# A change to a kernel

A Trainium2 kernel in raw Bass. Each change is traced through the code before it is run; then its result is given, and at the end why.

## The inputs

From the reference program:

~~~python
D_MODEL = 1024
BATCH = 1
SEQ = 256
DEPTH = 2
N_MIXERS = 2
N_POOL_LAYERS = (DEPTH + 1) // 2
N_ATTN_LAYERS = DEPTH // 2
POOL_WINDOWS = (2, 4, 8, 16)
N_POOL_GROUPS = len(POOL_WINDOWS)
POOL_GROUP_DIM = D_MODEL // N_POOL_GROUPS
HEAD_DIM = 64
N_Q_HEADS = D_MODEL // HEAD_DIM
N_KV_HEADS = 4
GQA_GROUP = N_Q_HEADS // N_KV_HEADS
WINDOW = 128
BLOCK = 128
ROPE_THETA = 500000.0
ROT_DIM = HEAD_DIM // 4
D_FF = 2816
LN_EPS = 1e-5
DEEPNORM_ALPHA = (2 * DEPTH) ** 0.25
DEEPNORM_BETA = (8 * DEPTH) ** -0.25
NEG_INF = -1e30
kernel_name = "hybrid_pool_swa_sink_macaron_deepnorm"
_drawn_inputs = setup_inputs
def setup_inputs(seed: int = 0) -> dict:
    key = jax.random.key(seed)
    ks = jax.random.split(key, 16)
    f32 = jnp.float32
    D, F = D_MODEL, D_FF
    QKV = (N_Q_HEADS + 2 * N_KV_HEADS) * HEAD_DIM
    x = jax.random.normal(ks[0], (BATCH, SEQ, D), f32)
    offs = jax.random.randint(ks[1], (BATCH, 1), 0, 1024, dtype=jnp.int32)
    positions = jnp.arange(SEQ, dtype=jnp.int32)[None, :] + offs
    ln_g = 1.0 + 0.02 * jax.random.normal(ks[2], (DEPTH, 3, D), f32)
    ln_b = 0.02 * jax.random.normal(ks[3], (DEPTH, 3, D), f32)
    ffn_w_gate = jax.random.normal(ks[4], (DEPTH, 2, D, F), f32) * D ** -0.5
    ffn_w_up = jax.random.normal(ks[5], (DEPTH, 2, D, F), f32) * D ** -0.5
    ffn_w_down = jax.random.normal(ks[6], (DEPTH, 2, F, D), f32) * (F ** -0.5 * DEEPNORM_BETA)
    pool_w = jax.random.normal(ks[7], (N_POOL_LAYERS, N_POOL_GROUPS, POOL_GROUP_DIM, POOL_GROUP_DIM), f32) * (POOL_GROUP_DIM ** -0.5 * DEEPNORM_BETA)
    pool_b = 0.01 * jax.random.normal(ks[8], (N_POOL_LAYERS, D), f32)
    pool_scale = 1.0 + 0.1 * jax.random.normal(ks[9], (N_POOL_LAYERS, D), f32)
    attn_w_qkv = jax.random.normal(ks[10], (N_ATTN_LAYERS, D, QKV), f32) * D ** -0.5
    attn_b_qkv = 0.01 * jax.random.normal(ks[11], (N_ATTN_LAYERS, QKV), f32)
    attn_sinks = 0.5 * jax.random.normal(ks[12], (N_ATTN_LAYERS, N_Q_HEADS), f32)
    attn_w_o = jax.random.normal(ks[13], (N_ATTN_LAYERS, N_Q_HEADS * HEAD_DIM, D), f32) * ((N_Q_HEADS * HEAD_DIM) ** -0.5 * DEEPNORM_BETA)
    attn_b_o = 0.01 * jax.random.normal(ks[14], (N_ATTN_LAYERS, D), f32)
    return {"x": x, "positions": positions, "ln_g": ln_g, "ln_b": ln_b,
            "ffn_w_gate": ffn_w_gate, "ffn_w_up": ffn_w_up, "ffn_w_down": ffn_w_down,
            "pool_w": pool_w, "pool_b": pool_b, "pool_scale": pool_scale,
            "attn_w_qkv": attn_w_qkv, "attn_b_qkv": attn_b_qkv, "attn_sinks": attn_sinks,
            "attn_w_o": attn_w_o, "attn_b_o": attn_b_o}
def setup_inputs(seed=0):
    import zlib
    import numpy as np
    out = dict(_drawn_inputs(seed))
    spreads = {}
    factors = {'pool_b': 8.0, 'attn_b_qkv': 8.0, 'attn_sinks': 8.0, 'attn_b_o': 8.0}
    for name, (base, spread) in spreads.items():
        noise = np.random.default_rng([zlib.crc32(name.encode()), seed]).standard_normal(out[name].shape)
        drawn = base * np.exp(spread * noise) if base else spread * noise
        out[name] = __import__('jax').numpy.asarray(drawn.astype(out[name].dtype))
    for name, factor in factors.items():
        out[name] = (out[name] * factor).astype(out[name].dtype)
    return out
~~~

## The kernel

This version passes the check below. Parts that the changes do not touch are left out, as marked.

~~~python
import math
from contextlib import ExitStack
import numpy as np
import concourse.bass as bass
from concourse import mybir
P = 128
D = 1024
S = 256
F = 2816
KT = D // P
TT = S // P
UNITS = F // P
FFNS = 4
HD = 64
# ... lines 15 to 19 left out
WINDOWS = (2, 4, 8, 16)
GC = D // len(WINDOWS)
ALPHA = 4.0 ** 0.25
# ... lines 23 to 27 left out
POOL_UNITS = 2
# ... lines 29 to 35 left out
D_POOL = UNITS
D_WO = 3 * UNITS + POOL_UNITS
X0 = [g - RAW_UNITS for g in G0]
X_QKV = G_QKV - RAW_UNITS
EXTRA = 2
G_SLOTS = 3
D_SLOTS = 4
T_EVENT = {1: 1, 2: 2, 3: 3, 4: 4}
FFN_NORM = [0, 2, 3, 5]
FFN_EVENT = [0, 1, 2, 4]
QKV_EVENT = 3
def trunk_kernel(nc, x, positions, ln_g, ln_b, w_gate, w_up, w_down, pool_w, pool_b, pool_scale,
# ... lines 48 to 54 left out
    with ExitStack() as ctx:
        def sb(name, shape, dt=f32):
            return ctx.enter_context(nc.sbuf_tensor(name, shape, dt))
        def sem(name):
            return ctx.enter_context(nc.semaphore(name))
        raw_g = sb("raw_g", [P, 2, 2, 2048])
        raw_d = sb("raw_d", [P, 2, 2, 1024])
        g_hi = sb("g_hi", [P, G_SLOTS, 2048], f32r)
        g_lo = sb("g_lo", [P, G_SLOTS, 2048], f32r)
        d_hi = sb("d_hi", [P, D_SLOTS, 1024], f32r)
        d_lo = sb("d_lo", [P, D_SLOTS, 1024], f32r)
        xT = sb("xT", [P, KT, 2, S], f32r)
        xT_hi, xT_lo = xT[:, :, 0, :], xT[:, :, 1, :]
        hT_hi = sb("hT_hi", [P, D_SLOTS, S], f32r)
        hT_lo = sb("hT_lo", [P, D_SLOTS, S], f32r)
        xn = sb("xn", [P, TT, D])
        q_sb = sb("q_sb", [P, TT, 512])
        kx = sb("kx", [P, 1024 + 256 + P])
# ... lines 73 to 75 left out
        gb = sb("gb", [P, 2, D])
        aux = sb("aux", [P, 1536])
        cst = sb("cst", [P, 4, P])
        stats = sb("stats", [P, 2, 6])
        mv = sb("mv", [P, 2, 2])
        rstd = sb("rstd", [P, 2, 2])
        mhalf = sb("mhalf", [P, 1])
# ... lines 83 to 87 left out
        sm = sb("sm", [P, 2, 6, 4])
        vd = sb("vd", [P, TT, NKV, HD])
        qT = sb("qT", [P, KT, S])
# ... lines 91 to 96 stand in the diff
        sc = [gu[:, :, :, :].rearrange("p u a s -> p (u a s)")[:, 0:4 * (P + 1)].rearrange("p (h j) -> p h j", h=4),
              hf_sink[:, :].rearrange("p (h j) -> p h j", h=4)]
        pT0 = kx[:, 0:512].rearrange("p (h q) -> p h q", h=4)
        pT1 = gb[:, 1, :].rearrange("p (b h q) -> p b h q", b=2, h=4)
        ps = ctx.enter_context(nc.psum_tensor("ps", [P, 8, 512], f32))
        ACC = [[ps[:, 2 * t + h, :] for h in range(2)] for t in range(TT)]
        WORK = 4
        g_in = [sem("g_in0"), sem("g_in1")]
        unit0_in = [sem("unit0_gate_in"), sem("unit0_up_in"), sem("unit0_down_in")]
        d_in = [sem("d_in0"), sem("d_in1")]
        g_hi_done = sem("g_hi_done")
# ... lines 108 to 114 stand in the diff
        gu_done = sem("gate_up_read")
        silu_done = sem("silu_done")
        hf_done = sem("hf_done")
        h_hi_done = sem("h_hi_done")
        h_lo_done = sem("h_lo_done")
        acc_done = sem("acc_done")
# ... lines 121 to 123 left out
        xn_done = sem("xn_done")
        tr_done = sem("tr_done")
        xf_lo_done = sem("xf_lo_done")
        xf_up_done = sem("xf_up_done")
        x_hi_done = sem("x_hi_done")
# ... lines 129 to 136 stand in the diff
        scale_in = sem("ln_scale_in")
        offset_in = sem("ln_offset_in")
        aux_in = sem("aux_in")
        b_o_in = sem("b_o_in")
# ... lines 141 to 149 left out
        qkv_done = sem("qkv_done")
        qkv_sb = sem("qkv_sb")
        dup_done = sem("dup_done")
        qkT_ps = sem("qkT_ps")
        qkT_done = sem("qkT_done")
# ... lines 155 to 163 left out
        oT_ps = sem("oT_ps")
        oT_hi_done = sem("oT_hi_done")
# ... lines 166 to 172 stand in the diff
        def raw_unit(G, half):
            c = raw_g[:, (G // 2) % 2, half, :].rearrange("p (k f) -> p k f", k=KT)
            return c[:, :, (G % 2) * P:(G % 2 + 1) * P]
        def raw_qkv(G, half):
            return raw_g[:, (G // 2) % 2, G % 2, half * 1024:(half + 1) * 1024].rearrange("p (k f) -> p k f", k=KT)
        def g_slot(f, u):
            if f is None:
                return (0, EXTRA, 1, 0, 1, 0)[u]
            if f > 0 and u == 1:
                return EXTRA
            return (u == 0) * (f > 1) if f > 0 and u < 2 else (u - 1) % 2 if f == 1 else u % 2
        def next_splits(f, u, it):
# ... lines 185 to 192 stand in the diff
            return ps[:, WORK + 2 + t, :].rearrange("p (u m f) -> p u m f", u=2, m=2)
        def g_half(buf, slot, half):
            return buf[:, slot, half * 1024:(half + 1) * 1024].rearrange("p (k f) -> p k f", k=KT)
        def split_unit(f, u):
            return (X_QKV + u, G_QKV + u, raw_qkv) if f is None else (X0[f] + u, G0[f] + u, raw_unit)
# ... lines 198 to 206 left out
        def _(sp):
# ... lines 208 to 213 left out
            def load_gate_up(f, c, it=0):
                C = G0[f] // 2 + c
                if f == 0 and c == 2:
                    sp.wait_ge(g_used, RAW_UNITS)
                elif f > 0 or c > 2:
                    sp.wait_ge(g_lo_done, 2 * (X0[f] + 2 * c - 2) + 8 * it)
                dst = raw_g[:, C % 2, :, :].rearrange("p m (k f) -> p m k f", k=KT)
                for m, w in enumerate((gate_v, up_v)):
# ... lines 222 to 232 stand in the diff
            first = raw_g[:, 0, :, :].rearrange("p m (k f) -> p m k f", k=KT)
            for t in range(TT):
                sp.dma_start(xn[:, t, :], x[0, t * P:(t + 1) * P, :]).then_inc(x_in[t], 16)
                sp.dma_start(first[:, t, :, 0:P], (gate_v, up_v)[t][0, :, :, 0:P]).then_inc(unit0_in[t], 16)
            for m, w in enumerate((gate_v, up_v)):
                sp.dma_start(first[:, m, :, P:2 * P], w[0, :, :, P:2 * P]).then_inc(g_in[0], 16)
            sp.dma_start(raw_d[:, 0, 0, :], down_v[0, :, 0, :]).then_inc(unit0_in[2], 16)
            load_gate_up(0, 1)
            for h in range(2):
                sp.dma_start(raw_d[:, 0, 1, 512 * h:512 * (h + 1)], down_v[0, :, 1, 512 * h:512 * (h + 1)]).then_inc(d_in[0], 16)
# ... lines 243 to 249 stand in the diff
                load_gate_up(f, 2)
                load_down(f, 2)
                with sp.Fori(0, (UNITS // 2 - 3) // 2) as it:
# ... lines 253 to 257 left out
                if f == 2:
                    for i, j in enumerate((2, 0, 1)):
                        C = G_QKV // 2 + i
                        sp.wait_ge(g_lo_done, 2 * (X_QKV - 2 + 2 * i))
                        for m in range(2):
                            sp.dma_start(raw_g[:, C % 2, m, :].rearrange("p (k c) -> p k c", k=4),
                                         qkv_v[:, 4 * m:4 * m + 4, 512 * j:512 * (j + 1)]).then_inc(g_in[C % 2], 16)
                        if i < 2:
# ... lines 266 to 271 stand in the diff
                    sp.dma_start(out[0, t * P:(t + 1) * P, 512 * h:512 * (h + 1)], xn[:, t, 512 * h:512 * (h + 1)]).then_inc(out_done, 16)
            sp.wait_ge(out_done, 64)
        @block.gpsimd
        def _(gp):
            for j in range(HALF):
                gp.memset(invf[:, j:j + 1], float(np.float32(THETA) ** np.float32(-2.0 * j / ROT)))
            gp.memset(mhalf[:, :], -0.5).then_inc(consts, 1)
            gp.wait_ge(g_used, 4)
            gp.dma_start(band[:, :, :], bands.rearrange("g p c -> p g c")).then_inc(band_in, 16)
# ... lines 281 to 289 stand in the diff
                    gp.wait_ge(small_in, 32)
                    gp.wait_ge(h_lo_done, 3 * UNITS)
                elif i > 1:
# ... lines 293 to 319 stand in the diff
            def duplicate(t):
                act.wait_ge(qkv_sb, t + 1)
                act.activation(kd[:, t, :, 1, :], kd[:, t, :, 0, :], ACT.Copy).then_inc(dup_done, 1)
            def transposed(c, t):
                act.wait_ge(qkT_ps, 2 * c + t + 1)
                bank = ps[:, (2 if c == 2 else WORK + 2) + t, :].rearrange("p (a s) -> p a s", a=4)
                if c == 0:
                    act.activation(kT[:, :, t * P:(t + 1) * P], bank, ACT.Copy).then_inc(qkT_done, 1)
                else:
                    act.activation(qT[:, 4 * c - 4:4 * c, t * P:(t + 1) * P], bank, ACT.Copy, scale=SCALE).then_inc(qkT_done, 1)
# ... lines 330 to 345 left out
            def o_hi(i):
                g, n = TASKS[i]
                act.wait_ge(oT_ps, i + 1)
                act.activation(xT_hi[:, 2 * g:2 * g + 2, n * P:(n + 1) * P], ps[:, WORK + 3, 0:2 * P].rearrange("p (a q) -> p a q", a=2),
                               ACT.Copy).then_inc(oT_hi_done, 1)
# ... lines 351 to 355 left out
            wo_split(1)
            g_split(None, 4)
            transposed(0, 0)
# ... lines 359 to 364 stand in the diff
            for i in range(len(TASKS)):
                if i >= 1:
                    o_hi(i - 1)
# ... lines 368 to 385 stand in the diff
                X, G, src = split_unit(f, u)
                if halves[0] == 0:
                    act.wait_ge(g_in[(G // 2) % 2], 32 * (G // 4 + 1) + 32 * it)
                    if f is None:
                        after(act, g_used, G_QKV + (-1, 0, 0, 1, 3, 4)[u])
                    elif f == 0:
                        after(act, g_used, 0 if u < 4 else G - 1 + 4 * it)
                    else:
                        after(act, g_used, G0[f] + (-1, 0, 0, 2)[u] if u < 4 else G - 1 + 4 * it)
                for half in halves:
                    act.activation(g_half(g_hi, g_slot(f, u), half), src(G, half), ACT.Copy).then_inc(g_hi_done, 1)
            def d_split(E, it=0):
                if E == 0:
                    act.wait_ge(unit0_in[2], 16)
                else:
                    act.wait_ge(d_in[(E // 2) % 2], 32 * (E // 4 + 1) + 32 * it)
                after(act, d_used, E - D_SLOTS + 1 + 4 * it)
                act.activation(d_hi[:, E % D_SLOTS, :], raw_d[:, (E // 2) % 2, E % 2, :], ACT.Copy).then_inc(d_hi_done, 1)
# ... lines 404 to 418 left out
            def unit(f, u, it=0):
                ahead = next_splits(f, u, it)
# ... lines 421 to 427 left out
                else:
                    silu_of(f, u, it)
                    for a in ahead[0:1]:
                        g_split(*a)
                h_hi_of(f, u, it)
                if f == 0 and u == 0:
# ... lines 434 to 441 stand in the diff
            def first_units(f):
                d_split(D0[f])
                d_split(D0[f] + 1)
# ... lines 445 to 448 left out
                act.activation(hT_hi[:, slot:slot + 2, :], hT_bank(), ACT.Copy).then_inc(h_hi_done, 2)
# ... lines 450 to 476 left out
            for f in range(FFNS):
# ... lines 478 to 487 left out
                with act.Fori(0, (UNITS - 6) // 4) as it:
                    for u in range(4, 8):
                        unit(f, u, it)
# ... lines 491 to 504 stand in the diff
                if f == 2:
                    channel_major(QKV_EVENT)
                    attention_act(act, g_split, d_split)
                    enter(3)
        def rotary_tables(dve, link):
# ... lines 510 to 512 left out
            for i in range(4):
                grid = 2.0 ** (9 + 11 * i)
                part = math.floor(turn * grid) / grid if i < 3 else float(np.float32(turn))
# ... lines 516 to 536 left out
        def attention_dve(dve, link, g_split, d_split, residual_bias):
# ... lines 538 to 563 left out
            def scores(i):
                g, n = TASKS[i]
                s = sc[i % 2]
                if n == 0:
                    dve.wait_ge(s_done, i + 1)
                    after(dve, pT_ps, i - 1)
                    ins = dve.tensor_tensor(s[:, :, 0:P], two_banks[:, :, 0:P], cst[:, 1:2, :].to_broadcast([P, 4, P]), ALU.add)
                else:
                    dve.wait_ge(diag_done, g + 1)
                    ins = dve.copy_predicated(s[:, :, 0:P], cst[:, 2:3, :].bitcast(i32).to_broadcast([P, 4, P]), two_banks[:, :, 0:P])
                ins.then_inc(s_sb, 1)
                dve.wait_ge(s_sb, i + 1)
                dve.wait_ge(sink_in, i + 1)
                dve.tensor_reduce(sm[:, i % 2, 1, :], s[:, :, :], axis=AX.X, op=ALU.max, negate=True).then_inc(m_done, 1)
            def probabilities(i):
                st = sm[:, i % 2]
                dve.wait_ge(e_done, i + 1)
                link(dve.reciprocal(st[:, 0, :], st[:, 3, :]))
                dve.tensor_tensor(sc[i % 2][:, :, 0:P], sc[i % 2][:, :, 0:P], st[:, 0, :].rearrange("p (h a) -> p h a", a=1).to_broadcast([P, 4, P]), ALU.mult).then_inc(p_done, 1)
# ... lines 583 to 596 left out
            dve.wait_ge(aux_in, 48)
# ... lines 598 to 602 left out
            chunk(0, 1)
            g_split(None, 3)
            d_split(D_WO)
# ... lines 606 to 633 stand in the diff
            def note(ins):
                count[0] += 1
                ins.then_inc(order, 1)
                return count[0]
            def link(ins):
                dve.wait_ge(order, note(ins))
            def g_split(f, u, it=0, halves=(0, 1)):
                X, G, src = split_unit(f, u)
                for half in halves:
# ... lines 643 to 649 stand in the diff
                both = ps[:, WORK + 2 * (u % 2):WORK + 2 * (u % 2) + 2, :]
                dve.tensor_tensor(gu[:, u % 2, :, :], both[:, :, 0:S], gu[:, u % 2, :, :], ALU.add).then_inc(gu_done, 1)
            def h_of(f, u, it=0):
                dve.wait_ge(silu_done, UNITS * f + u + 1 + 4 * it)
                up = unit_bank(u, 1)[:, 0:S] if u in DIRECT else gu[:, u % 2, 1, :]
                dve.tensor_tensor(hf[:, u % 2, :], gu[:, u % 2, 0, :], up, ALU.mult).then_inc(hf_done, 1)
            def h_lo_of(f, u, it=0):
                dve.wait_ge(h_hi_done, UNITS * f + u + 1 + 4 * it)
                slot = (D0[f] + u) % D_SLOTS
                dve.tensor_tensor(hT_lo[:, slot, :], hf[:, u % 2, :], hT_hi[:, slot, :].bitcast(f32), ALU.subtract).then_inc(h_lo_done, 1)
            def unit(f, u, it=0):
                ahead = next_splits(f, u, it)
# ... lines 662 to 668 left out
                else:
                    h_of(f, u, it)
                    for a in ahead[0:1]:
                        g_split(*a)
                h_lo_of(f, u, it)
                if f == 0 and u == 0:
# ... lines 675 to 682 stand in the diff
                                  tokens_bank(t)[:, :, 1, :], ALU.mult).then_inc(hf_done, 1)
            def first_units(f):
                d_split(D0[f])
# ... lines 686 to 688 left out
                dve.wait_ge(h_hi_done, UNITS * f + 2)
                slot = D0[f] % D_SLOTS
                dve.tensor_tensor(hT_lo[:, slot:slot + 2, :], hT_bank(), hT_hi[:, slot:slot + 2, :].bitcast(f32), ALU.subtract).then_inc(h_lo_done, 2)
                g_split(f, 3, halves=(1,))
                d_split(D0[f] + 2)
            def enter(f):
# ... lines 695 to 698 left out
                g_split(f, RAW_UNITS)
            HALVES = [slice(512 * h, 512 * (h + 1)) for h in range(2)]
# ... lines 701 to 708 stand in the diff
                    residual_sum(n, t, h)
                    last = dve.bn_stats(stats[:, h, :], xn[:, t, HALVES[h]])
# ... lines 711 to 713 left out
                link(dve.bn_aggr(mv[:, t, :], stats[:, :, :].rearrange("p a b -> p (a b)")))
                dve.tensor_scalar(rstd[:, t, 0:1], mv[:, t, 1:2], EPS / ALPHA ** 2, None, ALU.add).then_inc(stat_done, 1)
            def centre(n, t):
# ... lines 717 to 731 stand in the diff
                    variance(n, t)
                    if t == 1 and between:
# ... lines 734 to 742 left out
            def residual_bias(t, bias):
                dve.scalar_tensor_tensor(xn[:, t, :], bias, 1.0 / ALPHA, xn[:, t, :], ALU.mult, ALU.add).then_inc(res_done, 1)
# ... lines 745 to 749 left out
            for f in range(FFNS):
# ... lines 751 to 754 left out
                for u in range(2 if f > 0 else 0, 4):
                    unit(f, u)
                    if f == 0 and u == 2:
                        rotary_tables(dve, link)
                with dve.Fori(0, (UNITS - 6) // 4) as it:
# ... lines 760 to 785 stand in the diff
                elif f == 2:
                    layer_norm(3, between=lambda: x_lo(QKV_EVENT, 0))
                    x_lo(QKV_EVENT, 1)
                    attention_dve(dve, link, g_split, d_split, residual_bias)
# ... lines 790 to 827 stand in the diff
            def qkv(c, half, t, used=False, part=None, d_counted=False):
                X, slot = X_QKV + 2 * c + half, g_slot(None, 2 * c + half)
                bank = ps[:, (2 * c + t) % 4, :]
                tok = slice(t * P, (t + 1) * P)
                if part != 1:
                    if c == 0:
                        pe.wait_ge(x_hi_done, 4 * e + 2 * t + half + 1)
                    if c == 2 and half == 0:
                        pe.wait_ge(qkv_sb, t + 1)
                    for j in range(4):
                        if t == 0 and j % 2 == 0:
                            pe.wait_ge(g_lo_done, 2 * X + j // 2 + 1)
                        w_hi, w_lo = (b[:, slot, 512 * j:512 * (j + 1)] for b in (g_hi, g_lo))
# ... lines 841 to 852 left out
            def to_channels(c, t, used=False):
                if c == 0:
                    pe.wait_ge(dup_done, t + 1)
                    pe.wait_ge(x_lo_done, 4 * e + 4)
                else:
                    pe.wait_ge(qkv_sb, 2 * c + t + 1)
                    if c == 1:
                        pe.wait_ge(qkT_done, t + 1)
                for j in range(4):
                    src = kd[:, t, j, :, :].rearrange("p e d -> p (e d)") if c == 0 else q_sb[:, t, P * j:P * (j + 1)]
                    last = pe.transpose(ps[:, (2 if c == 2 else WORK + 2) + t, P * j:P * (j + 1)], src, ident)
                    if j == 0 and used:
                        last.then_inc(g_used, 1)
                last.then_inc(qkT_ps, 1)
            def scores(i):
# ... lines 868 to 875 stand in the diff
                        rows = slice(HD * e, HD * (e + 1))
                        last = pe.matmul(two_banks[:, 2 * e + a, 0:(n + 1) * P], qT[rows, 2 * g + a, n * P:(n + 1) * P],
                                         kT[rows, g, 0:(n + 1) * P], start=True, stop=True)
                last.then_inc(s_done, 1)
            def probs_T(i):
                if i == 0:
                    pe.wait_ge(qkT_done, 3)
                pe.wait_ge(p_done, i + 1)
                for h in range(4):
                    last = pe.transpose(ps[:, WORK + 2, P * h:P * (h + 1)], sc[i % 2][:, h, 0:P], ident)
                last.then_inc(pT_ps, 1)
            def values(i):
# ... lines 888 to 900 left out
            def wo(k, ts=(0, 1), hs=(0, 1)):
                if ts[0] == 0:
                    pe.wait_ge(oT_lo_done, 2 * (k // 2) + (2 if ts[-1] == 1 else 1))
                    if k == 0:
                        pe.wait_ge(qkT_done, 6)
                else:
                    pe.wait_ge(oT_lo_done, 2 * (k // 2) + 2)
                down(D_WO + k, xT_hi[:, k, :], xT_lo[:, k, :], ts, k == 0, k == WO_UNITS - 1, hs=hs)
# ... lines 909 to 917 left out
            qkv(1, 0, 1).then_inc(g_used, 1)
            qkv(1, 1, 0).then_inc(qkv_done, 1)
            to_channels(0, 0)
            qkv(1, 1, 1).then_inc(qkv_done, 1)
            to_channels(0, 1, used=True)
            to_channels(1, 0)
            qkv(2, 0, 0)
            scores(0)
# ... lines 926 to 942 stand in the diff
                    wo(5, (0,))
                else:
                    wo(4, (1,))
# ... lines 946 to 953 left out
        def _(pe):
            ident = cst[:, 0, :]
            def three(out_, l_hi, l_lo, r_hi, r_lo, start, stop):
                pe.matmul(out_, l_hi, r_hi, start=start, stop=False)
                pe.matmul(out_, l_hi, r_lo, start=False, stop=False)
                return pe.matmul(out_, l_lo, r_hi, start=False, stop=stop)
# ... lines 960 to 1000 left out
            def gate_up(f, u, it=0, ms=(0, 1)):
# ... lines 1002 to 1004 left out
                for m in ms:
                    for k in range(KT):
                        w_hi, w_lo = g_half(g_hi, slot, m)[:, k, :], g_half(g_lo, slot, m)[:, k, :]
                        bank = unit_bank(u, m)
                        if u in DIRECT:
                            last = three(bank[:, 0:S], w_hi, w_lo, xT_hi[:, k, :], xT_lo[:, k, :], k == 0, k == KT - 1)
# ... lines 1011 to 1013 left out
                        last = pe.matmul(bank[:, S:2 * S], w_lo, xT_hi[:, k, :], start=False, stop=False)
                        if k > 0:
                            last = pe.matmul(bank, w_hi, xT[:, k, :, :], start=False, stop=k == KT - 1)
                if ms[-1] == 1:
# ... lines 1018 to 1024 stand in the diff
                        tok = slice(t * P, (t + 1) * P)
                        last = three(ACC[t][h], l_hi[:, tok], l_lo[:, tok], w_hi, w_lo, first, final)
                        if final:
                            last.then_inc(acc_done, 1)
                if not final and ts[-1] == TT - 1 and hs[-1] == 1:
                    last.then_inc(d_used, 1)
            def ffn_down(f, u, ts=(0, 1), it=0, hs=(0, 1)):
                if ts[0] == 0:
                    pe.wait_ge(h_lo_done, UNITS * f + u + 1 + 4 * it)
                if u == 0:
                    pe.wait_ge(x_lo_done, 4 * FFN_EVENT[f] + 4)
                E = D0[f] + u
# ... lines 1037 to 1047 left out
            for f in range(FFNS):
# ... lines 1049 to 1082 left out
                    for u in (last_u + 2, last_u + 3):
                        ffn_down(f, u, (0,), hs=(h,))
                for h in range(2):
# ... lines 1086 to 1092 stand in the diff
        "attn_w_qkv", "attn_b_qkv", "attn_sinks", "attn_w_o", "attn_b_o"]
def pool_bands():
    full = np.zeros((4, S, S), np.float64)
# ... lines 1096 to 1119 left out
~~~

## The check

Each version is built for the chip and then run in the instruction-level simulator with its race detector on. The run must end, and the outputs must be finite and agree with the reference within bounds. A version can fail by a data race, a semaphore race, a deadlock, NaN or inf, wrong values, a read of memory that it has not written, or a refusal by the build. The simulator fills memory that was never written with NaN and refuses most reads of bytes that still belong to an earlier tile.

## Change 1, to the kernel above

~~~diff
--- before.py
+++ after.py
@@ -91,6 +91,7 @@
         kT = sb("kT", [P, NKV, S])
         band = qT[:, :, :].rearrange("p k s -> p (k s)")[:, 0:4 * 384].rearrange("p (g c) -> p g c", g=4)
         xf = qT[:, :, :].rearrange("p k s -> p (k s)").rearrange("p (t k s) -> p t k s", t=TT, k=KT)
+        uT = [v.rearrange("p (k s) -> p k s", k=KT) for v in (q_sb[:, :, :].rearrange("p t c -> p (t c)"), kT[:, :, :].rearrange("p g s -> p (g s)"))]
         pool_s = q_sb[:, :, :].rearrange("p t c -> p (t c)")
         pool_bs = kT[:, :, :].rearrange("p g s -> p (g s)")
         kd = kx[:, 0:1024].rearrange("p (t g e d) -> p t g e d", t=TT, g=NKV, e=2)
@@ -108,7 +109,8 @@
         g_lo_done = sem("g_lo_done")
         d_hi_done = sem("d_hi_done")
         d_lo_done = sem("d_lo_done")
-        d_scaled = sem("d_scaled")
+        d_scaled = sem("pool_weights_scaled")
+        bias_done = sem("pool_bias_done")
         g_used = sem("g_used")
         d_used = sem("d_used")
         low_done = sem("gate_up_low_read")
@@ -129,8 +131,7 @@
         x_lo_done = sem("x_lo_done")
         res_done = sem("res_done")
         u_done = sem("u_done")
-        u_hi_done = sem("u_hi_done")
-        u_lo_done = sem("u_lo_done")
+        u_sb = sem("u_sb")
         x_in = [sem("x_in0"), sem("x_in1")]
         small_in = sem("small_in")
         band_in = sem("band_in")
@@ -166,7 +167,16 @@
         oT_lo_done = sem("oT_lo_done")
         y_done = sem("y_done")
         out_done = sem("out_done")
+        WO_AT = ((), (), (2,), (), (3, 4), (5,), (6, 7), ())
         TASKS = [(g, n) for g in range(NKV) for n in range(TT)]
+        def ln_scale(n):
+            return aux[:, 0:D] if n == 1 else gb[:, 0, :]
+        def ln_offset(n):
+            return kx[:, 0:D] if n == 1 else aux[:, 0:D] if n == 4 else gb[:, 1, :]
+        def d_count(E):
+            return E - (POOL_UNITS if E > D_POOL else 0)
+        def pool_raw(j):
+            return raw_d[:, (D_POOL // 2) % 2, j, :]
         def after(eng, s, value):
             if not isinstance(value, int) or value > 0:
                 eng.wait_ge(s, value)
@@ -185,8 +195,10 @@
             if 1 <= u < UNITS - 2:
                 return [(f, u + 2, it)]
             if f in (1, 2) and u == UNITS - 2:
-                return [(f + 1 if f == 1 else None, v, 0) for v in range(2)]
+                return [next_first(f, 0)]
             return []
+        def next_first(f, u):
+            return (f + 1 if f != 2 else None, u)
         def hT_bank():
             return ACC[0][0].rearrange("p (u s) -> p u s", u=2)
         def tokens_bank(t):
@@ -222,11 +234,13 @@
                     sp.dma_start(dst[:, m], w[f, :, :, bass.ds(2 * P * c + 4 * P * it, 2 * P)]).then_inc(g_in[C % 2], 16)
             def load_down(f, c, it=0):
                 E = D0[f] // 2 + c
-                after(sp, d_lo_done, 2 * (E - 1) + 4 * it)
+                after(sp, d_lo_done, d_count(2 * (E - 1)) + 4 * it)
+                if E == D_POOL // 2 + 2:
+                    sp.wait_ge(acc_done, 8)
                 for m in range(2):
                     sp.dma_start(raw_d[:, E % 2, m, :], down_v[f, :, bass.ds(2 * c + m + 4 * it, 1), :].rearrange("p a d -> p (a d)")).then_inc(d_in[E % 2], 16)
             def load_d(E, srcs):
-                after(sp, d_lo_done, 2 * (E - 1))
+                after(sp, d_lo_done, d_count(2 * (E - 1)))
                 for m, src in enumerate(srcs):
                     dst = raw_d[:, E % 2, m, :]
                     sp.dma_start(dst.rearrange("p (g d) -> p g d", g=4) if len(src.shape) == 3 else dst, src).then_inc(d_in[E % 2], 16)
@@ -243,7 +257,7 @@
             load_down(0, 1)
             for f in range(FFNS):
                 if f > 0:
-                    for c in range(2):
+                    for c in range(1 if f == 3 else 0, 2):
                         load_gate_up(f, c)
                     for c in range(2):
                         load_down(f, c)
@@ -266,6 +280,8 @@
                             load_d(D_WO // 2 + i, [wo_v[:, 2 * i + m] for m in range(2)])
                     for i in range(2, 4):
                         load_d(D_WO // 2 + i, [wo_v[:, 2 * i + m] for m in range(2)])
+                        if i == 2:
+                            load_gate_up(3, 0)
             for t in range(TT):
                 for h in range(2):
                     sp.wait_ge(y_done, 2 * t + h + 1)
@@ -281,9 +297,28 @@
             gp.dma_start(pool_s, pool_scale[0:1, :].to_broadcast([P, D])).then_inc(aux_in, 16)
             gp.dma_start(pool_bs, pool_b[0:1, :].to_broadcast([P, D])).then_inc(aux_in, 16)
             def load_scale(n):
-                gp.dma_start(gb[:, 0, :], ln_g[n // 3, n % 3:n % 3 + 1, :].to_broadcast([P, D])).then_inc(scale_in, 16)
+                gp.dma_start(ln_scale(n), ln_g[n // 3, n % 3:n % 3 + 1, :].to_broadcast([P, D])).then_inc(scale_in, 16)
             def load_offset(n):
-                gp.dma_start(gb[:, 1, :], ln_b[n // 3, n % 3:n % 3 + 1, :].to_broadcast([P, D])).then_inc(offset_in, 16)
+                gp.dma_start(ln_offset(n), ln_b[n // 3, n % 3:n % 3 + 1, :].to_broadcast([P, D])).then_inc(offset_in, 16)
+            def low_half(f, u, half):
+                X, G, src = split_unit(f, u)
+                gp.wait_ge(g_hi_done, 2 * X + half + 1)
+                gp.wait_ge(g_lo_done, 2 * X + half)
+                gp.tensor_tensor(g_half(g_lo, g_slot(f, u), half), src(G, half), g_half(g_hi, g_slot(f, u), half).bitcast(f32),
+                                 ALU.subtract).then_inc(g_lo_done, 1)
+            def attention_pool():
+                gp.dma_start(gb[:, 0, :], b_o[0:1, :].to_broadcast([P, D])).then_inc(b_o_in, 16)
+                sink(0)
+                sink(1)
+                gp.wait_ge(res_done, 2)
+                load_scale(4)
+                for i in range(2, len(TASKS)):
+                    if i == 4:
+                        gp.wait_ge(qkv_sb, 6)
+                        load_offset(4)
+                    sink(i)
+                for half in range(2):
+                    low_half(3, 1, half)
             def sink(i):
                 g = TASKS[i][0]
                 if i == 0:
@@ -293,27 +328,40 @@
                     gp.wait_ge(e_done, i - 1)
                 gp.tensor_copy(sc[i % 2][:, :, P].rearrange("p (e a) -> p e a", e=2),
                                sinkb[:, 4 * g:4 * g + 4].rearrange("p (a e) -> p e a", e=2)).then_inc(sink_in, 1)
+            load_scale(0)
+            load_offset(0)
+            gp.wait_ge(aux_in, 32)
+            gp.tensor_tensor(pool_bs, pool_bs, pool_s, ALU.mult).then_inc(bias_done, 1)
+            gp.wait_ge(bias_done, 1)
+            gp.tensor_scalar(pool_bs, pool_bs, 1.0 / ALPHA, None, ALU.mult).then_inc(bias_done, 1)
+            gp.wait_ge(bias_done, 2)
+            gp.wait_ge(offset_in, 16)
+            gp.tensor_tensor(ln_offset(0), ln_offset(0), pool_bs, ALU.add).then_inc(bias_done, 1)
+            gp.wait_ge(scale_in, 16)
+            load_scale(1)
+            load_offset(1)
+            gp.wait_ge(d_in[(D_POOL // 2) % 2], 32 * (D_POOL // 4 + 1))
+            for j in range(POOL_UNITS):
+                gp.tensor_tensor(pool_raw(j), pool_raw(j), pool_s, ALU.mult).then_inc(d_scaled, 1)
             for n in range(6):
                 if n > 0:
                     gp.wait_ge(xn_done, 4 * n)
-                if n != 4:
-                    load_scale(n)
-                    load_offset(n)
-                else:
-                    gp.dma_start(gb[:, 0, :], b_o[0:1, :].to_broadcast([P, D])).then_inc(b_o_in, 16)
-                    sink(0)
-                    sink(1)
-                    gp.wait_ge(res_done, 4)
-                    load_scale(4)
-                    for i in range(2, len(TASKS)):
-                        sink(i)
-                    gp.wait_ge(oT_ps, len(TASKS))
-                    load_offset(4)
+                if n in (1, 3, 5):
+                    load_scale(n + (n == 1))
+                    load_offset(n + (n == 1))
+                elif n == 2:
+                    gp.dma_start(aux[:, 0:1536], b_qkv[0:1, :].to_broadcast([P, 1536])).then_inc(aux_in, 16)
+                elif n == 4:
+                    attention_pool()
                 for t in range(TT):
+                    if n == 0:
+                        if t == 1:
+                            gp.wait_ge(xn_done, 2)
+                        low_half(1, 1, t)
+                    elif t == 0 and n in (2, 3):
+                        low_half(*next_first(n - 1, 1), 1)
                     gp.wait_ge(stat_done, 2 * n + t + 1)
                     gp.tensor_tensor(rstd[:, t, 1:2], rstd[:, t, 0:1], mhalf[:, :], ALU.pow).then_inc(rstd_done, 1)
-                if n == 1:
-                    gp.dma_start(aux[:, 0:1536], b_qkv[0:1, :].to_broadcast([P, 1536])).then_inc(aux_in, 16)
         def attention_act(act, g_split, d_split):
             def wo_split(k):
                 d_split(D_WO + k)
@@ -359,6 +407,7 @@
             transposed(0, 1)
             transposed(1, 0)
             g_split(None, 5)
+            act.activation(sm[:, 0, 5, 0:1], mhalf[:, :], ACT.Exp)
             transposed(1, 1)
             exps(0)
             diag(1)
@@ -368,18 +417,17 @@
                 if i + 1 < len(TASKS):
                     exps(i + 1)
                 pT_copy(i)
-                if i == 1:
-                    transposed(2, 0)
-                    transposed(2, 1)
                 if i + 2 < len(TASKS):
                     diag(i + 2)
-                if 1 <= i < len(TASKS) - 1:
-                    wo_split(i + 1)
-                if i >= len(TASKS) - 2:
-                    if i == len(TASKS) - 2:
-                        act.activation(sm[:, 0, 5, 0:1], mhalf[:, :], ACT.Silu)
-                    g_split(3, i - len(TASKS) + 2)
+                if i in (1, 2):
+                    transposed(2, i - 1)
+                for k in WO_AT[i]:
+                    wo_split(k)
+            g_split(3, 0)
+            g_split(3, 1, halves=(0,))
             o_hi(len(TASKS) - 1)
+            g_split(3, 1, halves=(1,))
+            act.activation(sm[:, 0, 5, 0:1], mhalf[:, :], ACT.Silu)
         @block.scalar
         def _(act):
             def g_split(f, u, it=0, halves=(0, 1)):
@@ -434,8 +482,10 @@
                     g_split(0, RAW_UNITS)
                 if u + 1 < UNITS:
                     d_split(D0[f] + u + 1, it)
-                for a in ahead[1:2]:
-                    g_split(*a)
+                if f == 0 and u == UNITS - 2:
+                    g_split(1, 0)
+                if f < 3 and u == UNITS - 1:
+                    g_split(*next_first(f, 1))
             def silu_tokens(f, t):
                 act.wait_ge(*((tokens_done, f) if t == 0 else (g_used, G0[f] + 2)))
                 act.activation(gu[:, t, 0, :].rearrange("p (u f) -> p u f", u=2), tokens_bank(t)[:, :, 0, :], ACT.Silu).then_inc(silu_done, 1)
@@ -491,14 +541,12 @@
                 for u in range(UNITS - 2, UNITS):
                     unit(f, u)
                 if f == 0:
-                    for k in range(POOL_UNITS):
-                        act.wait_ge(d_scaled, k + 1)
-                        d_split(D_POOL + k)
-                    for c in range(KT // 2):
-                        act.wait_ge(u_done, c + 1)
-                        act.activation(xT_hi[:, 2 * c:2 * c + 2, :], ps[:, WORK + c, :].rearrange("p (k s) -> p k s", k=2), ACT.Copy).then_inc(u_hi_done, 1)
-                    g_split(1, 0)
-                    g_split(1, 1)
+                    act.wait_ge(d_scaled, POOL_UNITS)
+                    for t in range(TT):
+                        for c in range(2):
+                            act.wait_ge(u_done, 2 * t + c + 1)
+                            act.activation(uT[t][:, 4 * c:4 * c + 4, :], ps[:, WORK + 2 * t + c, :].rearrange("p (k s) -> p k s", k=4),
+                                           ACT.Copy).then_inc(u_sb, 1)
                     enter(1)
                 if f == 1:
                     enter(2)
@@ -606,28 +654,40 @@
             d_split(D_WO + 1)
             g_split(None, 4)
             dve.wait_ge(b_o_in, 16)
-            for t in range(TT):
-                chunk(1, t)
-                residual_bias(t, gb[:, 0, :])
-            g_split(None, 5)
+            chunk(1, 0)
+            residual_bias(0, gb[:, 0, :])
+            chunk(1, 1)
+            g_split(None, 5, halves=(0,))
             scores(0)
+            g_split(None, 5, halves=(1,))
             probabilities(0)
             scores(1)
+            residual_bias(1, gb[:, 0, :])
             for i in range(len(TASKS)):
-                if i >= 1:
-                    probabilities(i)
-                if i < 2:
-                    chunk(2, i)
                 if i >= 1:
                     o_lo(i - 1)
                 pT_masked(i)
-                if i + 2 < len(TASKS):
+                if i == 0 or TASKS[i][1] == 0:
+                    if i + 2 < len(TASKS):
+                        scores(i + 2)
+                    if i + 1 < len(TASKS):
+                        probabilities(i + 1)
+                    if i == 0:
+                        chunk(2, 0)
+                elif i == 1:
                     scores(i + 2)
-                if 1 <= i < len(TASKS) - 1:
-                    d_split(D_WO + i + 1)
-                if i >= len(TASKS) - 2:
-                    g_split(3, i - len(TASKS) + 2)
+                    probabilities(i + 1)
+                    chunk(2, 1)
+                else:
+                    if i + 1 < len(TASKS):
+                        probabilities(i + 1)
+                    if i + 2 < len(TASKS):
+                        scores(i + 2)
+                for k in WO_AT[i]:
+                    d_split(D_WO + k)
+            g_split(3, 0, halves=(0,))
             o_lo(len(TASKS) - 1)
+            g_split(3, 0, halves=(1,))
         @block.vector
         def _(dve):
             count = [0]
@@ -643,7 +703,7 @@
                     dve.wait_ge(g_hi_done, 2 * X + half + 1 + 8 * it)
                     dve.tensor_tensor(g_half(g_lo, g_slot(f, u), half), src(G, half), g_half(g_hi, g_slot(f, u), half).bitcast(f32), ALU.subtract).then_inc(g_lo_done, 1)
             def d_split(E, it=0):
-                dve.wait_ge(d_hi_done, E + 1 + 4 * it)
+                dve.wait_ge(d_hi_done, d_count(E) + 1 + 4 * it)
                 dve.tensor_tensor(d_lo[:, E % D_SLOTS, :], raw_d[:, (E // 2) % 2, E % 2, :], d_hi[:, E % D_SLOTS, :].bitcast(f32), ALU.subtract).then_inc(d_lo_done, 1)
             def gate_up_sum(f, u, it=0):
                 dve.wait_ge(low_done, WIDE * f + u - RAW_UNITS + 1 + 4 * it)
@@ -675,8 +735,13 @@
                     g_split(0, RAW_UNITS)
                 if u + 1 < UNITS:
                     d_split(D0[f] + u + 1, it)
-                for a in ahead[1:2]:
-                    g_split(*a)
+                if f == 0 and u == UNITS - 2:
+                    g_split(1, 0, halves=(0,))
+                if u == UNITS - 1:
+                    if f == 0:
+                        g_split(1, 0, halves=(1,))
+                    elif f < 3:
+                        g_split(*next_first(f, 1), halves=(0,))
             def h_tokens(f, t):
                 dve.wait_ge(silu_done, UNITS * f + t + 1)
                 dve.tensor_tensor(hf[:, t, :].rearrange("p (u f) -> p u f", u=2), gu[:, t, 0, :].rearrange("p (u f) -> p u f", u=2),
@@ -701,8 +766,8 @@
             def residual_sum(n, t, h):
                 coef = (1.0 if n in (1, 4) else 0.5) / ALPHA
                 dve.wait_ge(acc_done, 4 * n + 2 * t + h + 1)
-                if n in (1, 4):
-                    dve.wait_ge(res_done, 2 * (n // 4) + t + 1)
+                if n == 4:
+                    dve.wait_ge(res_done, t + 1)
                 link(dve.scalar_tensor_tensor(xn[:, t, HALVES[h]], ACC[t][h], coef, xn[:, t, HALVES[h]], ALU.mult, ALU.add))
             def variance(n, t):
                 for h in range(2):
@@ -717,15 +782,18 @@
                 if t == 0:
                     dve.wait_ge(scale_in, 16 * (n + 1))
                 for h in range(2):
-                    dve.scalar_tensor_tensor(xn[:, t, HALVES[h]], xn[:, t, HALVES[h]], mv[:, t, 0:1], gb[:, 0, HALVES[h]],
+                    dve.scalar_tensor_tensor(xn[:, t, HALVES[h]], xn[:, t, HALVES[h]], mv[:, t, 0:1], ln_scale(n)[:, HALVES[h]],
                                              ALU.subtract, ALU.mult).then_inc(cen_done, 1)
             def scale(n, t):
                 if t == 0:
-                    dve.wait_ge(offset_in, 16 * (n + 1))
+                    if n == 0:
+                        dve.wait_ge(bias_done, 3)
+                    else:
+                        dve.wait_ge(offset_in, 16 * (n + 1))
                 dve.wait_ge(rstd_done, 2 * n + t + 1)
                 for h in range(2):
                     dve.wait_ge(cen_done, 4 * n + 2 * t + h + 1)
-                    dve.scalar_tensor_tensor(xn[:, t, HALVES[h]], xn[:, t, HALVES[h]], rstd[:, t, 1:2], gb[:, 1, HALVES[h]],
+                    dve.scalar_tensor_tensor(xn[:, t, HALVES[h]], xn[:, t, HALVES[h]], rstd[:, t, 1:2], ln_offset(n)[:, HALVES[h]],
                                              ALU.mult, ALU.add).then_inc(xn_done if n < 5 else y_done, 1)
             def layer_norm(n, between=None):
                 for t in range(TT):
@@ -760,26 +828,9 @@
                     for u in range(4, 8):
                         unit(f, u, it)
                 unit(f, UNITS - 2)
-                if f == 0:
-                    dve.wait_ge(aux_in, 32)
-                    link(dve.tensor_tensor(pool_bs, pool_bs, pool_s, ALU.mult))
-                    dve.wait_ge(d_in[(D_POOL // 2) % 2], 32 * (D_POOL // 4 + 1))
-                    for j in range(POOL_UNITS):
-                        raw = raw_d[:, (D_POOL // 2) % 2, j, :]
-                        dve.tensor_tensor(raw, raw, pool_s, ALU.mult).then_inc(d_scaled, 1)
                 unit(f, UNITS - 1)
                 if f == 0:
                     layer_norm(0)
-                    for j in range(POOL_UNITS):
-                        d_split(D_POOL + j)
-                    for c in range(KT // 2):
-                        dve.wait_ge(u_hi_done, c + 1)
-                        dve.tensor_tensor(xT_lo[:, 2 * c:2 * c + 2, :], ps[:, WORK + c, :].rearrange("p (k s) -> p k s", k=2),
-                                          xT_hi[:, 2 * c:2 * c + 2, :].bitcast(f32), ALU.subtract).then_inc(u_lo_done, 1)
-                    for t in range(TT):
-                        residual_bias(t, pool_bs)
-                    g_split(1, 0)
-                    g_split(1, 1)
                     enter(1)
                 elif f == 1:
                     enter(2)
@@ -790,38 +841,36 @@
                     enter(3)
                 else:
                     layer_norm(5)
-        def pool_pe(pe, three):
+        def pool_pe(pe):
+            def means(t, src, columns, first, last):
+                for k in range(KT):
+                    if k % 4 == 0 and t == src:
+                        pe.wait_ge(xn_done, 2 * t + k // 4 + 1)
+                    out_ = ps[:, WORK + 2 * t + k // 4, (k % 4) * P:(k % 4 + 1) * P]
+                    ins = pe.matmul(out_, xn[:, src, k * P:(k + 1) * P], band[:, k // 2, columns:columns + P],
+                                    start=first and k % 4 == 0, stop=last and k % 4 == 3)
+                    if t == 0 and k == 0:
+                        ins.then_inc(d_used, 1)
+                    elif last and k % 4 == 3:
+                        ins.then_inc(u_done, 1)
+            def maps(t):
+                if t == 0:
+                    pe.wait_ge(d_scaled, POOL_UNITS)
+                for g in range(len(WINDOWS)):
+                    if g % 2 == 0:
+                        pe.wait_ge(u_sb, 2 * t + g // 2 + 1)
+                    for j in range(2):
+                        ins = pe.matmul(ACC[t][g // 2][:, (g % 2) * GC:(g % 2 + 1) * GC], uT[t][:, 2 * g + j, :],
+                                        pool_raw(j)[:, g * GC:(g + 1) * GC], start=j == 0, stop=j == 1)
+                    if g % 2 == 1:
+                        ins.then_inc(acc_done, 1)
             pe.wait_ge(band_in, 16)
             pe.wait_ge(hf_done, UNITS)
-            for t in range(TT):
-                for c in range(KT // 2):
-                    for k in (2 * c, 2 * c + 1):
-                        b = band[:, k // 2, :]
-                        o = ps[:, WORK + c, (k % 2) * S:(k % 2 + 1) * S]
-                        if k % 4 == 0:
-                            pe.wait_ge(xn_done, 2 * t + k // 4 + 1)
-                        if t == 0:
-                            last = pe.matmul(o, xn[:, 0, k * P:(k + 1) * P], b[:, 0:S], start=k % 2 == 0, stop=False)
-                            if k == 0:
-                                last.then_inc(d_used, 1)
-                        else:
-                            last = pe.matmul(o[:, P:S], xn[:, 1, k * P:(k + 1) * P], b[:, S:S + P], start=False, stop=k % 2 == 1)
-                    if t == 1:
-                        last.then_inc(u_done, 1)
-            for t in range(TT):
-                for g in range(len(WINDOWS)):
-                    for j in range(2):
-                        k, E = 2 * g + j, D_POOL + j
-                        if t == 0:
-                            pe.wait_ge(u_lo_done, g + 1)
-                            if g == 0:
-                                pe.wait_ge(d_lo_done, E + 1)
-                        tok = slice(t * P, (t + 1) * P)
-                        w_hi, w_lo = (b[:, E % D_SLOTS, g * GC:(g + 1) * GC] for b in (d_hi, d_lo))
-                        last = three(ACC[t][g // 2][:, (g % 2) * GC:(g % 2 + 1) * GC], xT_hi[:, k, tok], xT_lo[:, k, tok],
-                                     w_hi, w_lo, j == 0, j == 1)
-                    if g % 2 == 1:
-                        last.then_inc(acc_done, 1)
+            means(0, 0, 0, True, True)
+            means(1, 0, P, True, False)
+            maps(0)
+            means(1, 1, S, False, True)
+            maps(1)
         def attention_pe(pe, three, down, transposes):
             ident = cst[:, 0, :]
             e = QKV_EVENT
@@ -868,8 +917,8 @@
                 g, n = TASKS[i]
                 if i == 0:
                     pe.wait_ge(hf_done, 3 * UNITS)
-                if i in (0, 1, 4):
-                    pe.wait_ge(qkT_done, {0: 3, 1: 4, 4: 6}[i])
+                if i in (0, 1, 4, 5):
+                    pe.wait_ge(qkT_done, {0: 3, 1: 4, 4: 5, 5: 6}[i])
                 after(pe, s_sb, i)
                 for a in range(2):
                     for e in range(2):
@@ -926,17 +975,26 @@
             to_channels(1, 1)
             qkv(2, 0, 1).then_inc(g_used, 1)
             scores(1)
-            qkv(2, 1, 0).then_inc(qkv_done, 1)
-            for i in range(len(TASKS)):
+            qkv(2, 1, 0, part=0)
+            probs_T(0)
+            scores(2)
+            qkv(2, 1, 0, part=1).then_inc(qkv_done, 1)
+            values(0)
+            scores(3)
+            probs_T(1)
+            qkv(2, 1, 1).then_inc(qkv_done, 1)
+            to_channels(2, 0)
+            values(1)
+            scores(4)
+            probs_T(2)
+            to_channels(2, 1)
+            values(2)
+            wo(0)
+            for i in range(3, len(TASKS)):
                 if i + 2 < len(TASKS):
                     scores(i + 2)
                 probs_T(i)
-                if i == 0:
-                    qkv(2, 1, 1).then_inc(qkv_done, 1)
-                elif i == 1:
-                    to_channels(2, 0)
-                    to_channels(2, 1)
-                elif i < 6:
+                if i < 6:
                     wo(i - 2)
                 elif i == 6:
                     wo(4, (0,))
@@ -1018,7 +1076,7 @@
                     last.then_inc(g_used, 1)
             def down(E, l_hi, l_lo, ts, first, final, it=0, hs=(0, 1)):
                 if ts[0] == 0:
-                    pe.wait_ge(d_lo_done, E + 1 + 4 * it)
+                    pe.wait_ge(d_lo_done, d_count(E) + 1 + 4 * it)
                 for t in ts:
                     for h in hs:
                         w_hi, w_lo = (b[:, E % D_SLOTS, 512 * h:512 * (h + 1)] for b in (d_hi, d_lo))
@@ -1086,7 +1144,7 @@
                     for u in range(last_u + 1, UNITS):
                         ffn_down(f, u, (1,), hs=(h,))
                 if f == 0:
-                    pool_pe(pe, three)
+                    pool_pe(pe)
                 if f == 2:
                     attention_pe(pe, three, down, transposes)
 _INS = ["x", "positions", "ln_g", "ln_b", "ffn_w_gate", "ffn_w_up", "ffn_w_down", "pool_w", "pool_b", "pool_scale",
~~~

### Trace

1. Hunks in order.
- `uT` names `q_sb` and `kT` as two [P, 8, 128] views.
- Semaphores: `bias_done` and `u_sb` are new, `u_hi_done` and `u_lo_done` are gone.
- `WO_AT`, `ln_scale`, `ln_offset` (`aux`, `kx` or `gb`), `d_count` and `pool_raw` are added.
- `next_splits` gives one unit; `next_first` names the rest.
- SP: `d_count` in waits, `acc_done` 8 before E=13, `load_gate_up(3, 0)` moved earlier.
- GpSimd: pool scaling, bias fold, `low_half`, early LN loads, `attention_pool`.
- ACT and DVE: attention order, split halves, pool copies.
- PE: `pool_pe` in plain fp32, attention order, `d_count` in `down`.

2. `d_count`. D_POOL = 22. The pool units are no longer split, so f=0 ends with `d_hi_done` = `d_lo_done` = 22. E=24 gives d_count 22, and DVE waits for 23, the next increment. SP's E=12 waits for 22 and E=14 for 24, the two units of E=12. E=13 overwrites the pool's raw half; its `d_lo_done` wait is only 22, but `sp.wait_ge(acc_done, 8)` covers all of `maps`. These counts agree. `d_used` keeps its single pool increment, as the removed code had.

3. Pool aliases. `uT[0]` lies on `pool_s` and `uT[1]` on `pool_bs`. Can ACT overwrite them before GpSimd reads them? `act.wait_ge(d_scaled, POOL_UNITS)` follows GpSimd's last read of `pool_s`, which is issued after the bias chain. The chain itself waits on `bias_done` 1 and 2 between dependent operations. Sizes are 1024 floats in each case, and `band` is in `qT`, which is untouched.

4. PSUM in the pool. `means(0, 0, ...)` writes banks 4 and 5; `means(1, 0, P, True, False)` then `means(1, 1, S, False, True)` write banks 6 and 7. Start is set at k=0 and k=4 only, so columns k=1..3 find clear bits and overwrite, then the second pass adds. That is the `first_mm` behaviour of the Trainium skill's PSUM page. `u_done` reaches 1, 2, then 3, 4, as ACT expects. `maps(0)` writes banks 0 and 1 after `xn_done` 2, so LN0's reads of them are over. xn tile 0 is last read in `means(1, 0)`, before `maps(0)` raises `acc_done` 5, so LN1's residual write is ordered.

5. Does the fold of `pool_b * pool_scale / ALPHA` into LN0's offset spoil the pool's own input? The bias enters xn, which `means` reads. It cancels only if each band column sums to zero (mean minus identity). The body of `pool_bands` is left out, so this stays undecided by the printed lines.

6. `g_lo_done` now has two writers. For unit (1,1) GpSimd waits `2 * X + half`, so DVE's halves of (1,0) come first. DVE's next increment is in `enter(1)`, after LN0, whose `scale` waits `rstd_done` 1 and 2; both are issued by GpSimd after the two `low_half` calls. For (2,1) and (None,1), DVE does half 0, GpSimd half 1 before the rstd of norms 2 and 3. For (3,1) both halves precede norm 4's rstd. The order holds in each case.

7. Attention order, first trips. PE: `probs_T(0)`, `scores(2)`, `values(0)`, `scores(3)`, `probs_T(1)`, `qkv(2, 1, 1)`. DVE at i=0: mask 0, `scores(2)`, `probabilities(1)`, chunk (2,0); at i=1: `o_lo(0)`, mask 1, `scores(3)`, `probabilities(2)`, chunk (2,1). ACT gives exps(1) at i=0 and exps(2), diag(3), transposed (2,0) at i=1. `scores(4)` on PE waits `qkT_done` 5, given at ACT i=1, and `scores(5)` waits 6, given at i=2. GpSimd's `qkv_sb` 6 before sink 4 needs only sinks 0..3. No cycle appears.

8. Last trips. With `d_used` equal to 68 at the start of wo, `wo_split(k)` waits for k-3 wo units. At ACT i=4, split 4 needs wo(0), which PE issues after `values(2)`; split 5 at i=5 needs wo(1). At i=6, split 7 needs wo(3), which PE issues at i=5. The earlier `wo_split(i + 1)` at i=6 had the same need, so that requirement is not new.

9. Norm buffers. b_o goes to `gb[:, 0]` after `xn_done` 16, scale 4 after `res_done` 2. Offset 4 goes to `aux` after `qkv_sb` 6, and b_qkv goes there after `xn_done` 8. The scratch of `rotary_tables` is left out, so its overlap with the early `aux` and `kx` loads cannot be judged.

10. Counts on `scale_in`. GpSimd issues load 0, then `gp.wait_ge(scale_in, 16)`, then load 1 into `aux`. The next load on that semaphore is at n=1: `gp.wait_ge(xn_done, 4 * n)` then `load_scale(n + (n == 1))`, which is load 2. Who has seen load 1 land by then? `xn_done` 4 means LN0 finished; for its scale and offset rows LN0 waits only for `scale_in` 16 and `bias_done` 3. The first wait for 32 is DVE's in `centre(1, 0)`, later than the event that releases load 2. So loads 1 and 2 can both be in flight, and `dve.wait_ge(scale_in, 16 * (n + 1))` for 32 can be met by load 0 plus load 2, or by a mixture of engine increments.

11. `offset_in` has the same shape: `gp.wait_ge(offset_in, 16)`, load 1 into `kx`, load 2 into `gb[:, 1]` after `xn_done` 4, and DVE's wait for 32 only in `scale(1, 0)`. Does the shared GpSimd queue order them? The Trainium skill's DMA page says two DMAs on one queue are not ordered in completion, and that two in flight sharing one semaphore can pass a wait before the first has fully landed. Nothing between closes it: the pool's `d_in` wait and the rstd waits carry no fact about load 1.

12. Other norms. Load 3 is issued after `xn_done` 12, behind DVE's wait for 48; load 4 after `xn_done` 16; load 5 after `xn_done` 20. Before the change every load followed the previous norm's wait, so only the pair 1 and 2 is open.

13. Weighing. Slots, counts and order close wherever the lines are printed. The bias fold and rotary scratch rest on lines left out. The finding is the two waits for 32 that either of two unordered DMA completions can meet; load 1 is issued much earlier and will normally land first, so values would likely come out right, but the ordering is absent on every schedule. The forecast is a semaphore race on `scale_in` at norm 1, with `offset_in` behind it; a pass remains possible if the detector takes one queue's completions as ordered.

Verdict before the run: it fails with a semaphore race (chance of passing: 40 in 100).

### Result

The version failed with a semaphore race.

~~~text
SemaphoreRace: DVE (I-1627) waits for semaphore $138 ln_scale_in >= 32, which can be met by Pool (I-466) (incremented it to 32) and also by Pool (I-483) (incremented it to 48): on hardware the wait may pass after either.
~~~

## Trying a fix

Steps 10 and 11 found it: DVE's wait for `ln_scale_in` 32 is norm 1's; Pool I-466, which raised it to 32, is load 1, and I-483, which raised it to 48, is load 2. `offset_in` has the same gap. Load 2 must be issued after load 1's completion.

~~~diff
--- before.py
+++ after.py
@@ -347,4 +347,7 @@
                 if n > 0:
                     gp.wait_ge(xn_done, 4 * n)
+                if n == 1:
+                    gp.wait_ge(scale_in, 32)
+                    gp.wait_ge(offset_in, 32)
                 if n in (1, 3, 5):
                     load_scale(n + (n == 1))
~~~

With the waits, load 2's increments on `scale_in` and `offset_in` come after load 1's, so norm 1's waits for 32 count only loads 0 and 1. Both loads are already issued, so the new waits cannot deadlock, and no count changes. The remaining risk is a fault hidden behind this one: rotary scratch over `aux` or `kx`, the band columns' sums, or the two writers of `g_lo_done`. Chance of passing: 77 in 100.

The patched version passed the check.

The run confirms that waiting for load 1 on both semaphores before load 2 is issued clears the race in the check; the patched version was not run on a chip. It does not prove the `offset_in` wait alone, since no run tested either line separately. The patch cures the fault and keeps the early loads. It gives up the overlap of load 2 with an unfinished load 1.

## Why change 1 failed

The deciding rule is the race detector's, backed by the Trainium skill's DMA page: two DMAs in flight on one semaphore can pass a wait before the first has landed. Before the change, each norm's load was issued behind DVE's wait for the one before it. A chip could thus read a partly written scale row in `aux`; load 1's long lead makes that unlikely (not run).

The trace in hindsight. The forecast was right, by the right cause. Step 10 decided it, and step 11 found the twin on `offset_in`, which the patched version also closes.

Step 6 is false in one place: "both are issued by GpSimd after the two `low_half` calls". `rstd_done` 1 comes between them, since the second call follows `gp.wait_ge(xn_done, 2)`. `rstd_done` 2 does follow both, so the order still holds.

Step 8's 68 rests on left-out lines. Steps 5 and 9 left the bias fold and rotary scratch open; since the patched version keeps both and passes, they cause no failure in the check. It settles nothing about the chip.

To carry over. When a prefetch moves a DMA ahead of the point where the previous load's consumer has waited, check for each semaphore that the two loads share, and whose wait either of them could meet, that the next load is issued only after the earlier one has been proved landed; a wait on an unrelated semaphore such as `xn_done` counts only if it lies behind such a proof.
